# A change to a kernel

A Trainium2 kernel in Tile. Each change is traced through the code before it is run; then its result is given, and at the end why.

## The inputs

From the reference program:

~~~python
D_MODEL = 2048
BATCH = 1
SEQ = 256
DEPTH = 1
MEM_LEN = 256
XA_HEADS = 4
XA_HEAD_DIM = D_MODEL // XA_HEADS
MIX_WIDTH = D_MODEL
POOL_WIDTH = MIX_WIDTH // 2
POOL_WINDOWS = (2, 4, 8, 16)
POOL_GROUP = POOL_WIDTH // len(POOL_WINDOWS)
DN_HEAD_DIM = 128
DN_WIDTH = MIX_WIDTH - POOL_WIDTH
DN_HEADS = DN_WIDTH // DN_HEAD_DIM
DN_CONV = 4
DN_CHUNK = 64
IN_WIDTH = POOL_WIDTH + 4 * DN_WIDTH + 2 * DN_HEADS
D_FF = 256 * ((8 * D_MODEL // 3 + 255) // 256)
FFN_CONV = 3
EPS = 1e-6
kernel_name = "hybrid_pool_deltanet_memxattn_convglu"
_drawn_inputs = setup_inputs
def setup_inputs(seed: int = 0) -> dict:
    key = jax.random.key(seed)
    ks = jax.random.split(key, 32)
    f32 = jnp.float32
    def nrm(i, shape, scale):
        return jax.random.normal(ks[i], shape, f32) * scale
    def gain(i, shape):
        return 1.0 + 0.02 * jax.random.normal(ks[i], shape, f32)
    dt = jnp.exp(jax.random.uniform(ks[7], (DEPTH, DN_HEADS), f32) * (math.log(0.1) - math.log(0.001)) + math.log(0.001))
    return {
        "x": nrm(0, (BATCH, SEQ, D_MODEL), 1.0),
        "mem": nrm(1, (BATCH, MEM_LEN, D_MODEL), 1.0),
        "mix_norm_g": gain(2, (DEPTH, D_MODEL)),
        "w_in": nrm(3, (DEPTH, D_MODEL, IN_WIDTH), D_MODEL ** -0.5),
        "w_pool": nrm(4, (DEPTH, len(POOL_WINDOWS), POOL_GROUP, POOL_GROUP), POOL_GROUP ** -0.5),
        "pool_scale": gain(5, (DEPTH, POOL_WIDTH)),
        "dn_conv_w": nrm(6, (DEPTH, DN_CONV, 3 * DN_WIDTH), DN_CONV ** -0.5),
        "dn_a_log": jnp.log(jax.random.uniform(ks[8], (DEPTH, DN_HEADS), f32, 1.0, 16.0)),
        "dn_dt_bias": dt + jnp.log(-jnp.expm1(-dt)),
        "dn_norm_g": gain(9, (DEPTH, DN_HEAD_DIM)),
        "w_mix_out": nrm(10, (DEPTH, MIX_WIDTH, D_MODEL), MIX_WIDTH ** -0.5),
        "xa_norm_g": gain(11, (DEPTH, D_MODEL)),
        "mem_norm_g": gain(12, (D_MODEL,)),
        "w_xq": nrm(13, (DEPTH, D_MODEL, D_MODEL), D_MODEL ** -0.5),
        "w_xkv": nrm(14, (DEPTH, D_MODEL, 2 * D_MODEL), D_MODEL ** -0.5),
        "w_xo": nrm(15, (DEPTH, D_MODEL, D_MODEL), D_MODEL ** -0.5),
        "ffn_norm_g": gain(16, (DEPTH, D_MODEL)),
        "w_gate": nrm(17, (DEPTH, D_MODEL, D_FF), D_MODEL ** -0.5),
        "w_up": nrm(18, (DEPTH, D_MODEL, D_FF), D_MODEL ** -0.5),
        "ffn_conv_w": nrm(19, (DEPTH, FFN_CONV, D_FF), FFN_CONV ** -0.5),
        "ffn_conv_b": nrm(20, (DEPTH, D_FF), 0.01),
        "w_down": nrm(21, (DEPTH, D_FF, D_MODEL), D_FF ** -0.5),
        "final_norm_g": gain(22, (D_MODEL,)),
    }
def setup_inputs(seed=0):
    import zlib
    import numpy as np
    out = dict(_drawn_inputs(seed))
    spreads = {}
    factors = {'mix_norm_g': 3.383,
     'pool_scale': 5.008,
     'dn_norm_g': 6.902,
     'xa_norm_g': 8.0,
     'mem_norm_g': 8.0,
     'ffn_norm_g': 14.463,
     'ffn_conv_b': 39.477,
     'final_norm_g': 7.99}
    for name, (base, spread) in spreads.items():
        noise = np.random.default_rng([zlib.crc32(name.encode()), seed]).standard_normal(out[name].shape)
        drawn = base * np.exp(spread * noise) if base else spread * noise
        out[name] = __import__('jax').numpy.asarray(drawn.astype(out[name].dtype))
    for name, factor in factors.items():
        out[name] = (out[name] * factor).astype(out[name].dtype)
    return out
~~~

## The kernel

This version passes the check below. Parts that the changes do not touch are left out, as marked.

~~~python
from contextlib import ExitStack
import numpy as np
import concourse.bacc as bacc
import concourse.bass as bass
import concourse.tile as tile
from concourse import mybir
from concourse.bass_utils import run_bass_kernel_spmd
F32 = mybir.dt.float32
F32R = mybir.dt.float32r
AF = mybir.ActivationFunctionType
ALU = mybir.AluOpType
AX = mybir.AxisListType
NOSYNC = mybir.DependencyInfo(mybir.DependencyClass.NoSync, mybir.DependencyReason.DATA)
P = 128
D = 2048
T = 256
M = 256
KT = D // P
HEADS = 8
NFF = 44
EPS = 1e-6
PRM = {}
# ... lines 23 to 27 left out
NPRM = _n
CST = {}
# ... lines 30 to 33 left out
NCST = _n
def hybrid_trunk(ctx, tc, a, out):
    nc = tc.nc
    act, dve, pool, pe = nc.scalar, nc.vector, nc.gpsimd, nc.tensor
    per = ctx.enter_context(tc.tile_pool(name="per", bufs=1))
    pre = ExitStack()
    psg = pre.enter_context(tc.tile_pool(name="psg", bufs=3, space=bass.MemoryType.PSUM))
    psd = pre.enter_context(tc.tile_pool(name="psd", bufs=4, space=bass.MemoryType.PSUM))
    pss = pre.enter_context(tc.tile_pool(name="pss", bufs=1, space=bass.MemoryType.PSUM))
    st = pre.enter_context(tc.tile_pool(name="st", bufs=1, side="right"))
    small = [pss, "s", 1]
    def big(name, shape, dt):
        return per.tile(shape, dt, name=name, tag="big", bufs=3)
    def ev(name, n=T):
        return per.tile([P, n], F32, name=name, tag="ev", bufs=4)
    lanes = {}
    def job(lane, gen):
        lanes.setdefault(lane, []).append(gen)
    def advance(lane):
        while lanes.get(lane):
            try:
                next(lanes[lane][0])
                return
            except StopIteration:
                lanes[lane].pop(0)
    def pump(anchor):
        for lane in list(lanes):
            if lanes[lane]:
                with tc.issue_after(anchor.ins):
                    advance(lane)
    def drain(lane):
        while lanes.get(lane):
            advance(lane)
    prm = per.tile([P, NPRM], F32, name="prm")
    cst = per.tile([P, NCST], F32, name="cst")
    def pv(k, i=None, j=None):
        s, e = PRM[k]
        if i is None:
            return prm[:, s:e]
        return prm[:, s + i:s + (i + 1 if j is None else j)]
    def cv(k):
        s, e = CST[k]
        return cst[:, s:e]
    def split(hi, lo, src):
        act.copy(hi, src)
        return dve.tensor_tensor(lo, src, hi.bitcast(F32), ALU.subtract)
    def split_scaled(hi, lo, src, g):
        act.activation(hi, src, AF.Copy, scale=g)
        dve.scalar_tensor_tensor(lo, src, g, hi.bitcast(F32), ALU.mult, ALU.subtract)
    def load_raw(src, shape, name):
        r = st.tile(shape, F32, name=name, tag="raw", bufs=3)
        nc.sync.dma_start(r, src)
        return r
    last_split = [None]
    def wsplit(raw, n, name):
        shape = [P, n, raw.shape[2]]
        out_ = []
        for g in range(0, raw.shape[1], n):
            m = min(n, raw.shape[1] - g)
            hi = st.tile(shape, F32R, name=name + "h", tag="whi", bufs=4)
            lo = st.tile(shape, F32R, name=name + "l", tag="wlo", bufs=4)
            last_split[0] = split(hi[:, :m], lo[:, :m], raw[:, g:g + m])
            out_.append((hi, lo))
        return out_
    def unit(src, name, raw=None):
        if raw is None:
            raw = load_raw(src, [P, src.shape[1], P], name)
        gr = wsplit(raw, 8, name)
        return lambda k: (gr[k // 8][0][:, k % 8, :], gr[k // 8][1][:, k % 8, :])
    def gemm_part(ps, u, src, k0, n, tot):
        i = None
        for k in range(n):
# ... lines 106 to 117 left out
    def gemm(units, src, nks, name):
        ps = psg.tile([P, 512], F32, name=name, tag="g")
        k0 = 0
        for u, nk in zip(units, nks):
            gemm_part(ps, u, src, k0, nk, sum(nks))
            k0 += nk
        return ps
    def evac(ps, name):
        c = ev(name + "c")
        act.copy(c, ps[:, T:])
        o = ev(name + "m")
        dve.tensor_tensor(o, ps[:, :T], c, ALU.add)
        return o
    def colsum(ps, sqs):
        for t in range(2):
            for n, sq in enumerate(sqs):
                pe.matmul(ps[:, t:t + 1], sq[:, t * P:(t + 1) * P], cv("ones")[:, :1],
                          start=n == 0, stop=n == len(sqs) - 1)
    def rfinish(sums, r, rb, name):
        ms = per.tile([P, 2], F32, name=name + "ms")
        dve.tensor_scalar(ms, sums, 1.0 / D, EPS, ALU.mult, ALU.add)
        pool.tensor_tensor(r, ms, cv("half")[:, :2], ALU.pow)
# ... lines 140 to 143 left out
            dve.tensor_scalar(dg[:, t * P:(t + 1) * P], cv("ident"), r[:, t:t + 1], None, ALU.mult)
        yield
        pb = small[0].tile([P, 512], F32, name=name + "pb", tag=small[1], bufs=small[2])
        pe.matmul(pb[:, :T], cv("ones"), dg, start=True, stop=True)
        act.copy(rb, pb[:, :T])
    def rtiles(name, bcast=True):
        r = per.tile([P, 2], F32, name=name + "r")
        return r, per.tile([P, T], F32, name=name + "rb", tag="rb", bufs=2) if bcast else None
    def rnorm(sqs, name, bcast=True):
        r, rb = rtiles(name, bcast)
        def run():
            yield
            ps = small[0].tile([P, 512], F32, name=name + "ps", tag=small[1], bufs=small[2])
            colsum(ps, sqs)
            yield from rfinish(ps[:, :2], r, rb, name)
        return r, rb, run()
    with tc.tile_pool(name="dn", bufs=1, reuse_waits="tile") as dn:
        nc.sync.dma_start(prm, a["prm"])
        hT = big("hT", [P, KT, 2, T], F32R)
        xraw = [st.tile([P, 8, T], F32, name="xraw", tag="raw", bufs=3) for _ in range(2)]
        w0 = st.tile([P, KT, P], F32, name="w0", tag="raw", bufs=3)
        ba = dn.tile([P, KT, 16], F32, name="ba", tag="sq", bufs=1)
        def ld(dst, src, lo, hi):
            nc.sync.dma_start(dst[:, lo:hi], src[:, lo:hi])
        ld(xraw[0], a["xT"][0], 0, 2)
# ... lines 169 to 176 left out
        bah = dn.tile([P, KT, 16], F32R, name="bah", tag="C", bufs=2)
        bal = dn.tile([P, KT, 16], F32R, name="bal", tag="C", bufs=2)
        hsrc = lambda k: hT[:, k]
        bps = psg.tile([P, 512], F32, name="bps", tag="g")
        ps0 = psg.tile([P, 512], F32, name="in_k", tag="g")
        u0 = [None, None]
        def first(ps, kt, h, l):
            full = hT[:, kt].rearrange("p s t -> p (s t)")
            if kt == KT - 1:
                pe.matmul(ps[:, T:], l, hT[:, kt, 0, :], start=False, stop=False)
                pe.matmul(ps, h, full, start=False, stop=True)
            else:
                pe.matmul(ps, h, full, start=kt == 0, stop=False)
                pe.matmul(ps[:, T:], l, hT[:, kt, 0, :], start=False, stop=False)
        for c in range(4):
# ... lines 192 to 196 left out
            if c % 2 == 1:
                g = c // 2
                hi = st.tile([P, 8, P], F32R, name="w0h", tag="whi", bufs=4)
                lo = st.tile([P, 8, P], F32R, name="w0l", tag="wlo", bufs=4)
# ... lines 201 to 210 left out
        sm = lambda name: dn.tile([P, HEADS, 2], F32, name=name)
        beta, sbA, rsA, sbeA, negA = (sm(n) for n in ("beta", "sbA", "rsA", "sbeA", "negA"))
        fl = lambda t: t.rearrange("p h t -> p (h t)")
        eg = dn.tile([P, 2, HEADS, 2], F32, name="eg")
        egc, egs = eg[:, 0], eg[:, 1]
        Dm = [dn.tile([P, 4, P], F32, name=f"Dm{p}") for p in range(4)]
        last_exp = [None]
        def decays():
            bc = dn.tile([16, T], F32, name="bc", tag="xp", bufs=3)
# ... lines 220 to 222 left out
            lps = pss.tile([P, 512], F32, name="lps", tag="s")
            for t in range(2):
                pe.transpose(lps[:, t * 16:(t + 1) * 16], bc[:, t * P:(t + 1) * P], cv("ident")[0:16, 0:16])
            lg = dn.tile([P, 2, 16], F32, name="lg")
# ... lines 227 to 238 left out
            ea = dn.tile([P, 8], F32, name="ea")
# ... lines 240 to 258 left out
            mgr = dn.tile([P, P], F32R, name="mgr", tag="ktok", bufs=1)
# ... lines 260 to 262 left out
            gps = pss.tile([P, 512], F32, name="gps", tag="s")
# ... lines 264 to 267 left out
            for q in range(4):
                gm = dn.tile([P, 4, P], F32, name="gm", tag="sq", bufs=1)
                for i in range(4):
                    dve.tensor_scalar(gm[:, i, :], cv("mle"), ggf[:, q * 4 + i:q * 4 + i + 1], None, ALU.mult)
                gh, gl = (dn.tile([P, 4, P], F32R, name=n, tag="C", bufs=2) for n in ("gh", "gl"))
# ... lines 273 to 275 left out
                dps = psd.tile([P, 512], F32, name="dps", tag="d")
# ... lines 277 to 282 left out
        Yall = dn.tile([P, 16, P], F32, name="Yall")
        Y = [Yall[:, 4 * p:4 * p + 4] for p in range(4)]
        pool.memset(Yall, 0.0)
        kall = dn.tile([P, HEADS, T], F32, name="kall")
        pt = lambda name: psd.tile([P, 4, P], F32, name=name, tag="d")
        st4 = lambda name, tag=None, bufs=1: dn.tile([P, 4, P], F32, name=name, tag=tag or name, bufs=bufs)
        sm4 = lambda name: dn.tile([P, 4], F32, name=name, tag=name, bufs=2)
        junk = lambda: dn.tile([P, P], F32, name="junk", tag="vse", bufs=1)
        def conv_feature(ps, comp, h, dst, name):
            m = evac(ps, name)
            xp = dn.tile([P, T + 3], F32, name=name + "xp", tag="xp", bufs=3)
            pool.memset(xp[:, 0:3], 0.0)
            pool.tensor_tensor(xp[:, 3:], m, rxb, ALU.mult)
            base = (comp * HEADS + h) * 4
            act.activation(dst, xp[:, 0:T], AF.Copy, scale=pv("dn_conv", base))
            for k in range(1, 4):
                dve.scalar_tensor_tensor(dst, xp[:, k:k + T], pv("dn_conv", base + k), dst, ALU.mult, ALU.add)
        U = []
        def key_pair(p):
            if p % 2 == 0:
                U.append(dn.tile([P, 8, P], F32, name="U", tag="u4", bufs=2))
# ... lines 304 to 327 left out
            pool.tensor_tensor(fl(rsA)[:, c], kn, cv("half")[:, 8:12], ALU.pow)
            dve.tensor_tensor(fl(sbeA)[:, c], sb, fl(egs)[:, c], ALU.mult)
            yield
        scr = ctx.enter_context(tc.tile_pool(name="scr", bufs=1, space=bass.MemoryType.DRAM))
        inv_done = [False] * 4
        def inverses():
            us = scr.tile([P, 16, P], F32, name="us")
            for g in range(2):
                nc.sync.dma_start(us[:, g * 8:(g + 1) * 8, :], U[g])
            W = dn.tile([P, 16, 16], F32, name="W", tag="vse", bufs=1)
# ... lines 338 to 340 left out
            V = dn.tile([P, 16, 16], F32, name="V", tag="ktok", bufs=1)
            pool.memset(V, 0.0)
            pool.memset(V.rearrange("p r c -> p (r c)")[:, ::17], 1.0)
            for j in range(15):
                n, w = j + 1, 15 - j
                tmp = dn.tile([P, n, w], F32, name="tmp", tag="Zc", bufs=1)
# ... lines 347 to 349 left out
            vs_ = scr.tile([P, 16, 16], F32, name="vscr")
# ... lines 351 to 356 left out
            for p in range(4):
                u4 = U[p // 2][:, (p % 2) * 4:(p % 2) * 4 + 4]
                for l in range(2):
                    C = st4("C", "C", 2)
                    pool.tensor_tensor(C, u4, lvl[:, l].unsqueeze(1).to_broadcast([P, 4, P]), ALU.mult)
                    Z = st4("Z", "sq")
# ... lines 363 to 381 left out
                Zc = dn.tile([P, 4, 64], F32, name="Zc", tag="Zc", bufs=1)
                act.copy(Zc[0:64], zp[0:64, :, 0:64])
                yield
                qp = psd.tile([P, 4, 64], F32, name="qp6", tag="d")
# ... lines 386 to 389 left out
                pp_ = psd.tile([P, 4, 64], F32, name="pp6", tag="d")
# ... lines 391 to 394 left out
        def delta_pair(p, q2, v2, z2):
# ... lines 396 to 399 left out
            def more(n):
                if p == 3:
                    for _ in range(n):
                        yield
# ... lines 404 to 415 left out
            pool.tensor_tensor(sq_, qn, cv("half")[:, :4], ALU.pow)
# ... lines 417 to 425 left out
            R = st4("R")
            for j in range(4):
                act.activation(R[:, j], vps[:, j], AF.Copy, scale=rs[:, j:j + 1])
            kps = psd.tile([P, 512], F32, name="kps", tag="d")
            for i in range(2):
                pe.transpose(kps[:, i * P:(i + 1) * P], kp[:, i, 0:P], cv("ident"))
            kt_ = dn.tile([P, 2, P], F32, name="ktok", tag="ktok", bufs=1)
# ... lines 433 to 438 left out
            wps = psd.tile([P, 2, P], F32, name="wps", tag="d")
# ... lines 440 to 442 left out
            vse = dn.tile([P, 2, P], F32, name="vse", tag="vse", bufs=1)
# ... lines 444 to 449 left out
            sps = psd.tile([P, 2, P], F32, name="sps", tag="d")
            for i in range(2):
                pe.matmul(sps[:, i], kt_[:, i], vse[:, i], start=True, stop=True)
            S = dn.tile([P, 2, P], F32, name="S", tag="vse", bufs=1)
# ... lines 454 to 456 left out
            cps = psd.tile([P, 2, 2, P], F32, name="cps", tag="d")
# ... lines 458 to 460 left out
            qse = dn.tile([P, 2, P], F32, name="qse", tag="ktok", bufs=1)
# ... lines 462 to 468 left out
            w1 = psd.tile([P, 2, P], F32, name="w1", tag="d")
# ... lines 470 to 490 left out
            pool.tensor_tensor(f2, f1, cv("half")[:, :4], ALU.pow)
# ... lines 492 to 505 left out
        def pool_out(n, mx, wp):
            for _ in range(6 + n):
                yield
            for o_ in range(2):
                wu = lambda k: (wp[:, 0, k, o_ * P:(o_ + 1) * P], wp[:, 1, k, o_ * P:(o_ + 1) * P])
                ps = psd.tile([P, 512], F32, name="pool", tag="d")
# ... lines 512 to 518 left out
        def pool_group(n):
            wpr = load_raw(a["w_pool"][n], [P, 2, 256], "wp")
            wp = dn.tile([P, 2, 2, 256], F32R, name="wp", tag="u4", bufs=2)
            split(wp[:, 0], wp[:, 1], wpr)
            mx = [dn.tile([P, 2, T], F32R, name="mx", tag="C", bufs=2) for _ in range(2)]
            for c in range(2):
# ... lines 525 to 527 left out
                A = dn.tile([P, T + 16], F32, name="pA", tag="xp", bufs=3)
# ... lines 529 to 531 left out
                for l in range(n + 1):
                    s = 1 << l
                    lo = 2 * s - 1
                    B = dn.tile([P, T + 16], F32, name="pB", tag="xp", bufs=3)
# ... lines 536 to 540 left out
                m16 = dn.tile([P, 16], F32, name="m16", tag="m16", bufs=1)
# ... lines 542 to 547 left out
        def memory():
            mT = big("mT", [P, KT, 2, T], F32R)
            mbox.append(mT)
            msum = dn.tile([P, 2], F32, name="msum")
            for c in range(2):
# ... lines 553 to 565 left out
                ps = pss.tile([P, 512], F32, name="mps", tag="s")
# ... lines 567 to 583 left out
        for p in range(4):
            q2, v2, z2 = (dn.tile([P, 2, T], F32, name=n, tag=n, bufs=b) for n, b in (("q2", 2), ("v2", 1), ("z2", 2)))
# ... lines 586 to 590 left out
            for i in range(2):
                ps = gemm([unit(a["w_in"][32 + 2 * p + i], "wi")], hsrc, [KT], "in_z")
                m = evac(ps, "z")
                pool.tensor_tensor(z2[:, i, :], m, rxb, ALU.mult)
            if yT is None:
                yT = big("yT", [P, KT, 2, T], F32R)
            job("dp", delta_pair(p, q2, v2, z2))
            if p == 1:
                job("mem", memory())
        for n in range(4):
            pool_group(n)
        mT = mbox[0]
        KV = big("KV", [P, 2, 16, T], F32)
        Kt = KV[:, 0]
        Vt = KV[:, 1].rearrange("p a b -> p (a b)").rearrange("p (m d) -> p m d", m=2)
        for f in range(16):
            ps = gemm([unit(a["w_k"][f], "wk")], lambda k: mT[:, k], [KT], "kk")
            if f == 0:
                drain("mem")
            m = evac(ps, "k")
            pool.tensor_tensor(Kt[:, f, :], m, rmb, ALU.mult)
        for n in range(4):
            pvs = [psd.tile([P, 512], F32, name="pvs", tag="d") for _ in range(2)]
            for kg in range(4):
                raw = load_raw(a["w_v"][n, kg], [P, 4, 512], "wv")
                gr = wsplit(raw, 2, "wv")
                for k in range(4):
                    kt = kg * 4 + k
# ... lines 619 to 626 left out
            for m_ in range(2):
                act.activation(Vt[:, m_, n * 512:(n + 1) * 512], pvs[m_], AF.Copy, scale=rm[:, m_:m_ + 1])
        drain("dn")
        drain("dp")
        drain("pool")
    xp_ = ctx.enter_context(tc.tile_pool(name="xres", bufs=1, reuse_waits="tile"))
    xres = xp_.tile([P, KT, T], F32, name="xres")
    for c in range(2):
        nc.sync.dma_start(xres[:, c * 8:(c + 1) * 8, :], a["xT"][c])
    def residual(ps, f):
        first = dve.tensor_tensor(xres[:, f, :], ps[:, :T], xres[:, f, :], ALU.add)
        dve.tensor_tensor(xres[:, f, :], ps[:, T:], xres[:, f, :], ALU.add)
        return first
    def squared(f, sqa, name):
        if f == 0:
            act.activation(sqa, xres[:, f, :], AF.Square)
            return
        s = ev(name + "s")
        act.activation(s, xres[:, f, :], AF.Square)
        pool.tensor_tensor(sqa, sqa, s, ALU.add)
    def ssum(name, n=1):
        return [xp_.tile([P, T], F32, name=f"{name}{i}", tag=f"ssum{i}", bufs=1) for i in range(n)]
    sq2 = ssum("sq2")
    h2T = big("h2T", [P, KT, 2, T], F32R)
    for f in range(16):
        ps = gemm([unit(a["w_mix"][f], "wm")], lambda k: yT[:, k], [KT], "mix")
        residual(ps, f)
        squared(f, sq2[0], "mix")
        split_scaled(h2T[:, f, 0, :], h2T[:, f, 1, :], xres[:, f, :], pv("xa_g", f))
    r2, _, r2run = rnorm(sq2, "r2", False)
    job("r", r2run)
    JS, JP = (0,), (1, 2, 3)
    hps = []
    def scaled_rows(h, f, n):
        for i in range(n):
            act.activation(h[:, i, :], xres[:, f + i, :], AF.Copy, scale=pv("ffn_g", f + i))
        split(hps[0][:, 0, f:f + n], hps[0][:, 1, f:f + n], h)
    def stationary(f):
        if f == 0:
            hps.append(big("hP", [P, 2, KT, T], F32R))
            hps.append(big("hS", [P, 2, len(JS), 4, 2 * P], F32R))
        if f == 14:
            scaled_rows(hq.tile([P, 3, T], F32, name="hc", tag="hc", bufs=2), 12, 3)
# ... lines 670 to 672 left out
        h = hq.tile([P, 4, T], F32, name="hc", tag="hc", bufs=2)
        scaled_rows(h, f - 3, 4)
        if j not in JS:
            return
        a11, a12, a21, a22 = (h[:, k:k + 2, t * P:(t + 1) * P] for t in range(2) for k in (0, 2))
        ss = hq.tile([P, 4, 2, P], F32, name="ss", tag="ss", bufs=1)
        s5, s6, s7, s3 = (ss[:, w] for w in range(4))
        pool.tensor_tensor(s5, a21, a22, ALU.subtract)
        dve.tensor_tensor(s7, a11, a21, ALU.subtract)
        pool.tensor_tensor(s6, a11, s5, ALU.subtract)
        dve.tensor_tensor(s3, a12, s6, ALU.subtract)
        fl4 = ss.rearrange("p w k t -> p w (k t)")
        split(hps[1][:, 0, JS.index(j)], hps[1][:, 1, JS.index(j)], fl4)
    oT = big("oT", [P, KT, 2, T], F32R)
    with tc.tile_pool(name="xa", bufs=1, reuse_waits="tile") as xa:
        sc = xa.tile([P, 2], F32, name="sc")
        nsc = xa.tile([P, 2], F32, name="nsc")
        def attend(h, qh, ql):
            kf = Kt[:, h * 4:h * 4 + 4, :]
            kh, kl = (xa.tile([P, 4, M], F32R, name=n, tag=n, bufs=1) for n in ("kh", "kl"))
            split(kh, kl, kf)
            yield
            sps = psd.tile([P, 2, M], F32, name="scps", tag="d")
# ... lines 696 to 701 left out
            mxs = xa.tile([P, 2], F32, name="mxs", tag="mxs", bufs=2)
            dve.tensor_reduce(mxs, sps, AX.X, ALU.max)
            nb = xa.tile([P, 2], F32, name="nb", tag="nb", bufs=2)
            dve.tensor_tensor(nb, mxs, nsc, ALU.mult)
            e = xa.tile([P, 2, M], F32, name="e", tag="e", bufs=1)
            sums = xa.tile([P, 2], F32, name="sums", tag="sums", bufs=2)
            for t in range(2):
                act.activation(e[:, t], sps[:, t], AF.Exp, bias=nb[:, t:t + 1], scale=sc[:, t:t + 1],
                               accum_out=sums[:, t:t + 1])
            rsum = xa.tile([P, 2], F32, name="rsum", tag="rsum", bufs=2)
            dve.reciprocal(rsum, sums)
            for t in range(2):
                dve.tensor_scalar(e[:, t], e[:, t], rsum[:, t:t + 1], None, ALU.mult)
            vh, vl = (xa.tile([P, 2, 512], F32R, name=n, tag=n, bufs=1) for n in ("vh", "vl"))
            split(vh, vl, Vt[:, :, h * 512:(h + 1) * 512])
            yield
            yield
            tps = psd.tile([P, 2, T], F32, name="tps", tag="d")
# ... lines 720 to 722 left out
            ph, pl = (xa.tile([P, 2, T], F32R, name=n, tag=n, bufs=1) for n in ("ph", "pl"))
            split(ph, pl, tps)
            yield
            for d2 in range(2):
                ops = psd.tile([P, 2, T], F32, name="ops2", tag="d")
# ... lines 728 to 736 left out
        for h in range(4):
            qh, ql = (xa.tile([P, 4, T], F32R, name=n, tag=n, bufs=2) for n in ("qh", "ql"))
# ... lines 739 to 747 left out
        sq3 = ssum("sq3")
        osrc = lambda k: oT[:, k]
        head = []
        for f in range(3):
            u = unit(a["w_xo"][f], "wo")
            ps = psg.tile([P, 512], F32, name="xo", tag="g")
# ... lines 754 to 756 left out
        for f in range(3):
            u, ps = head[f]
            gemm_part(ps, lambda k: u(k + 12), osrc, 12, 4, KT)
            residual(ps, f)
            squared(f, sq3[0], "xo")
    hq = pre.enter_context(tc.tile_pool(name="hq", bufs=1, reuse_waits="tile"))
    for f in range(3):
        stationary(f)
    for f in range(3, 16):
        ps = gemm([unit(a["w_xo"][f], "wo")], osrc, [KT], "xo")
        added = residual(ps, f)
        if f < 15:
            squared(f, sq3[0], "xo")
            stationary(f)
    NB = NFF // 4
    hP, hS = hps
    pre.close()
    pm = ctx.enter_context(tc.tile_pool(name="pm", bufs=1, space=bass.MemoryType.PSUM, reuse_waits="tile"))
    small[:] = [pm, "t", 2]
    fp = ctx.enter_context(tc.tile_pool(name="ff", bufs=1, reuse_waits="tile"))
    ring = big("ring", [P, 8, 1024], F32)
    xspill = scr.tile([2, P, D], F32, name="xspill")
    aspill = scr.tile([NB, P, 4, T], F32, name="aspill")
    bank = lambda name: pm.tile([P, 512], F32, name=name, tag="m", bufs=6)
    turn = lambda name: pm.tile([P, 2, T], F32, name=name, tag="t", bufs=2)
    half = lambda t: slice(t * P, (t + 1) * P)
    def plain(t, k):
        return lambda j, i: (hP[:, 0, 4 * j + k + i, half(t)], hP[:, 1, 4 * j + k + i, half(t)])
    def mixed(w):
        return lambda j, i: (hS[:, 0, JS.index(j), w, half(i)], hS[:, 1, JS.index(j), w, half(i)])
    A11, A12, A21, A22 = (plain(t, k) for t in range(2) for k in (0, 2))
    S5, S6, S7, S3 = (mixed(w) for w in range(4))
    def product(ps, stat, j, w, first=False, last=False):
        for i in range(2):
            xh, xl = stat(j, i)
            wh, wl = w[0][:, i], w[1][:, i]
            pe.matmul(ps, xh, wh, start=first and i == 0, stop=False, skip_group_check=True)
            pe.matmul(ps, xh, wl, start=False, stop=False, skip_group_check=True)
            m = pe.matmul(ps, xl, wh, start=False, stop=last and i == 1, skip_group_check=True)
        pump(m)
    head_b = NB - 3
    acts = {}
    def rows_of_x():
        for q in range(8):
            t, n = q % 2, q // 2
            yield
            tp = pm.tile([P, 512], F32, name="xtp", tag="t", bufs=2)
            for i in range(4):
                pe.transpose(tp[:, half(i)], xres[:, 4 * n + i, half(t)], cv("ident"))
            xt = fp.tile([P, 512], F32, name="xt", tag="sg", bufs=2)
            act.copy(xt, tp)
            nc.sync.dma_start(xspill[t, :, n * 512:(n + 1) * 512], xt)
            yield
    def convolve(b, cg, cu):
        if b == head_b:
            ac = acts[b] = fp.tile([P, 4, 2, T], F32R, name="ac", tag="ac", bufs=1)
        else:
            af = acts[b] = fp.tile([P, 4, T], F32, name="af", tag="af", bufs=2)
        for p in range(2):
            yield
            gt, ut = turn("gt"), turn("ut")
            for ps, src in ((gt, cg), (ut, cu)):
                for i in range(2):
                    for t in range(2):
                        pe.transpose(ps[:, i, half(t)], src[t][:, half(2 * p + i)], cv("ident"))
            yield
            sg = fp.tile([P, 2, T], F32, name="sg", tag="sg", bufs=2)
            for i in range(2):
                f = 4 * b + 2 * p + i
                act.activation(sg[:, i], gt[:, i], AF.Identity, bias=pv("ffn_cb", f), scale=pv("ffn_cw", 3 * f + 2))
                for s in (1, 2):
                    dve.scalar_tensor_tensor(sg[:, i, s:], gt[:, i, :T - s], pv("ffn_cw", 3 * f + 2 - s), sg[:, i, s:],
                                             ALU.mult, ALU.add)
                yield
            act.activation(sg, sg, AF.Silu)
            yield
            s = slice(2 * p, 2 * p + 2)
            if b == head_b:
                dve.tensor_tensor(sg, ut, sg, ALU.mult)
                yield
                split(ac[:, s, 0], ac[:, s, 1], sg)
            else:
                dve.tensor_tensor(af[:, s], ut, sg, ALU.mult)
            yield
        if b < head_b:
            nc.sync.dma_start(aspill[b], af)
    raw = lambda b, j, w: fp.tile([P, 2, 512], F32, name="wr", tag="wr", bufs=6)
    def load(b, j, w):
        r = raw(b, j, w)
        nc.sync.dma_start(r, a["w_gu"][b, j, :, w])
        return r
    def last_row():
        squared(15, sq3[0], "xo")
        scaled_rows(fp.tile([P, 1, T], F32, name="h15", tag="sg", bufs=2), 15, 1)
        r3, _, run = rnorm(sq3, "r3", False)
        job("r", run)
        return r3
    def parts(src):
        h = fp.tile([P, 2, 512], F32R, name="wh", tag="wh", bufs=5)
        l = fp.tile([P, 2, 512], F32R, name="wl", tag="wl", bufs=5)
        cast[:] = [act.copy(h, src)]
        less[:] = [dve.tensor_tensor(l, src, h.bitcast(F32), ALU.subtract)]
        return h, l
    cast, less = [], []
    slot = [0]
    def sumtile():
        slot[0] += 1
        return ring[:, slot[0] % 8].rearrange("p (i c) -> p i c", i=2)
    def results():
        return [fp.tile([P, 512], F32, name=n, tag=n, bufs=1) for n in ("c11", "c12", "c21", "c22", "q1", "u2")]
    job("xr", rows_of_x())
    c11, c12, c21, c22, q1, u2 = results()
    for b in range(NB):
        b1, b3, b5, b6, b7 = (bank(n) for n in ("b1", "b3", "b5", "b6", "b7"))
        t2s, b21s = {}, {}
        for j in JS:
            f_, l_ = j == JS[0], j == JS[-1]
            b11, b22, b12 = load(b, j, 0), load(b, j, 2), load(b, j, 1)
            w11, w22 = parts(b11), parts(b22)
            if (b, j) == (0, 0):
                tc.add_manual_dep(added.ins, less[-1].ins.name, NOSYNC, reason="the last row's sums behind the first parts")
                with tc.issue_after(cast[-1].ins):
                    r3 = last_row()
            product(b1, A11, j, w11, first=f_)
            product(b3, S3, j, w22, first=f_)
            t1, t2, t3 = sumtile(), sumtile(), sumtile()
            dve.tensor_tensor(t1, b11, b12, ALU.add)
            product(b5, S5, j, parts(t1), first=f_, last=l_)
            dve.tensor_tensor(t2, t1, b22, ALU.add)
            product(b6, S6, j, parts(t2), first=f_, last=l_)
            dve.tensor_tensor(t3, b12, b22, ALU.add)
            product(b7, S7, j, parts(t3), first=f_)
            t2s[j] = t2
            b21s[j] = load(b, j, 3)
        if b == 0:
            drain("r")
        if b:
            c11, c12, c21, c22, q1, u2 = results()
        act.copy(q1, b1)
        dve.tensor_tensor(u2, b6, q1, ALU.subtract)
        dve.tensor_tensor(q1, b5, u2, ALU.add)
        dve.tensor_tensor(c22, q1, b7, ALU.subtract)
        b2 = bank("b2")
        for j in JP:
            f_, l_ = j == JP[0], j == JP[-1]
            w = parts(load(b, j, 1))
            product(b3, A11, j, w)
            product(b2, A21, j, w, first=f_)
            w = parts(load(b, j, 2))
            product(b3, A12, j, w, last=l_)
            product(b2, A22, j, w, last=l_)
            w = parts(load(b, j, 0))
            product(b1, A11, j, w)
            product(b7, A21, j, w)
            w = parts(load(b, j, 3))
            product(b1, A12, j, w)
            product(b7, A22, j, w)
        act.activation(c22, c22, AF.Copy, scale=r3[:, 1:2])
        act.activation(q1, q1, AF.Copy, scale=r3[:, 0:1])
        act.activation(u2, u2, AF.Copy, scale=r3[:, 1:2])
        dve.scalar_tensor_tensor(c12, b3, r3[:, 0:1], q1, ALU.mult, ALU.add)
        dve.scalar_tensor_tensor(c22, b2, r3[:, 1:2], c22, ALU.mult, ALU.add)
        for j in JS:
            l_ = j == JS[-1]
            product(b1, A12, j, parts(b21s[j]), last=l_)
            dve.tensor_tensor(t2s[j], t2s[j], b21s[j], ALU.add)
            product(b7, A22, j, parts(t2s[j]), last=l_)
        act.activation(c11, b1, AF.Copy, scale=r3[:, 0:1])
        dve.scalar_tensor_tensor(c21, b7, r3[:, 1:2], u2, ALU.mult, ALU.subtract)
        job("cv", convolve(b, (c11, c21), (c12, c22)))
    drain("xr")
    arow = big("arow", [P, head_b, 4, T], F32)
    for b in range(head_b):
        nc.sync.dma_start(arow[:, b], aspill[b])
        acts[b] = arow[:, b]
    aring = big("aring", [P, 4, 4, 2, T], F32R)
    fin = big("fin", [P, 3, D], F32)
    for t in range(2):
        nc.sync.dma_start(fin[:, t], xspill[t])
    nc.sync.dma_start(fin[:, 2], a["fin_row"])
    acc = {}
    def accs(n):
        for t in range(2):
            acc[t, n] = bank("acc") if n < 3 else pm.tile([P, 512], F32, name="acc", tag="t", bufs=2)
    accs(0)
    accs(1)
    blocks = [head_b, head_b + 1, *range(head_b), NB - 1]
    order = [b * 4 + i for b in blocks for i in range(4)]
    def both(n):
        b = blocks[n]
        s = aring[:, n % 4]
        split(s[:, :, 0], s[:, :, 1], acts[b])
        acts[b] = s
    def down(k, t, n, w, first, last):
        ah, al = (acts[k // 4][:, k % 4, s, half(t)] for s in range(2))
        wh, wl = (x[:, n % 2] for x in w)
        pe.matmul(acc[t, n], ah, wh, start=first, stop=False)
        pe.matmul(acc[t, n], ah, wl, start=False, stop=False)
        return pe.matmul(acc[t, n], al, wh, start=False, stop=last)
    def rows(k, c):
        rw = fp.tile([P, 2, 512], F32, name="wd", tag="wr", bufs=6)
        nc.sync.dma_start(rw, a["w_down"][k, :, c])
        return parts(rw)
    both(1)
    steps = [(k, c) for c in range(2) for k in order[:4]] + [(k, c) for k in order[4:-2] for c in range(2)]
    for m, (k, c) in enumerate(steps):
        if m == 4:
            drain("cv")
            accs(2)
            accs(3)
        n = blocks.index(k // 4)
        if k % 4 == 2 and c == 0 and 0 < n < NB - 1:
            both(n + 1)
        w = rows(k, c)
        for t in range(2):
            for n in (2 * c, 2 * c + 1):
                i = down(k, t, n, w, k == order[0], False)
            pump(i)
    late = [(k, [rows(k, c) for c in range(2)]) for k in order[-2:]]
    fs = xp_.tile([P, 64], F32, name="fs")
    ssq, msf, rf = fs[:, 0:8].rearrange("p (t n) -> p t n", t=2), fs[:, 8:10], fs[:, 10:12]
    def scaled(t, c, eng):
        if eng is act:
            act.activation(fin[:, t, c], fin[:, t, c], AF.Copy, scale=rf[:, t:t + 1])
        else:
            dve.tensor_scalar(fin[:, t, c], fin[:, t, c], rf[:, t:t + 1], None, ALU.mult)
    col = lambda n, m=1: slice(n * 512, (n + m) * 512)
    for t in range(2):
        for n in range(4):
            for k, w in late:
                down(k, t, n, w[n // 2], False, k == order[-1])
            c = col(n)
            i = dve.tensor_tensor(fin[:, t, c], acc[t, n], fin[:, t, c], ALU.add)
            junk = fp.tile([P, 512], F32, name="fj", tag="sg", bufs=2)
            s = act.activation(junk, fin[:, t, c], AF.Square, accum_out=ssq[:, t, n:n + 1])
            if t == 1 and n in (1, 2):
                with tc.issue_after(s.ins):
                    scaled(0, col(2 * n - 2), act)
                with tc.issue_after(i.ins):
                    scaled(0, col(2 * n - 1), dve)
                nc.sync.dma_start(out[0, :, col(2 * n - 2, 2)], fin[:, 0, col(2 * n - 2, 2)])
            if (t, n) != (1, 3):
                with tc.issue_after(i.ins):
                    dve.tensor_tensor(fin[:, t, c], fin[:, t, c], fin[:, 2, c], ALU.mult)
        dve.tensor_reduce(msf[:, t:t + 1], ssq[:, t], AX.X, ALU.add)
        dve.tensor_scalar(msf[:, t:t + 1], msf[:, t:t + 1], 1.0 / D, EPS, ALU.mult, ALU.add)
        pool.tensor_tensor(rf[:, t:t + 1], msf[:, t:t + 1], cv("half")[:, :1], ALU.pow)
    scaled(1, col(2), dve)
    dve.scalar_tensor_tensor(fin[:, 1, col(3)], fin[:, 1, col(3)], rf[:, 1:2], fin[:, 2, col(3)], ALU.mult, ALU.mult)
    scaled(1, col(0, 2), act)
    nc.sync.dma_start(out[1, :, col(2, 2)], fin[:, 1, col(2, 2)])
    nc.scalar.dma_start(out[1, :, col(0, 2)], fin[:, 1, col(0, 2)])
def _constants():
    i = np.arange(P)
    r, c = i[:, None], i[None, :]
    blocks = np.zeros((P, NCST), np.float32)
    def put(k, v):
        s, e = CST[k]
        blocks[:, s:e] = v
    put("ident", r == c)
    put("ones", 1.0)
    put("mle", r <= c)
    put("mgt", r > c)
    lv = []
    for s in (16, 32):
        lv.append((r // (2 * s) == c // (2 * s)) & (r // s % 2 == 0) & (c // s % 2 == 1))
    put("lvl", np.concatenate(lv, 1))
    inv = np.concatenate([1.0 / np.minimum(np.arange(1, 17), w) for w in (2, 4, 8, 16)])
    put("inv", inv[None, :])
    put("half", np.array([-0.5] * 8 + [0.5] * 8)[None, :])
    return blocks
def _layout(inp):
    g = {k: np.asarray(v) for k, v in inp.items()}
    c = np.ascontiguousarray
    feat = lambda w: c(w.reshape(KT, P, -1, P).transpose(2, 1, 0, 3))
    w_in = g["w_in"][0]
    xkv = g["w_xkv"][0]
# ... lines 1034 to 1062 left out
def kernel(**inputs):
    nc = bacc.Bacc("TRN2", target_bir_lowering=False, num_devices=1, dynamic_dma_scratch_size=1024)
    arrays = _layout(inputs)
    a = {k: nc.dram_tensor(f"in_{k}", v.shape, mybir.dt.from_np(v.dtype), kind="ExternalInput").ap()
         for k, v in arrays.items()}
    out = nc.dram_tensor("out_0_dram", (2, P, D), F32, kind="ExternalOutput").ap()
    with tile.TileContext(nc) as tc:
        with ExitStack() as ctx:
            hybrid_trunk(ctx, tc, a, out)
    r = run_bass_kernel_spmd(nc, [{f"in_{k}": v for k, v in arrays.items()}], core_ids=[0])
    o = r.results[0]["out_0_dram"]
    return np.ascontiguousarray(o.reshape(1, T, D))
~~~

## The check

Each version is built for the chip and then run in the instruction-level simulator with its race detector on. The run must end, and the outputs must be finite and agree with the reference within bounds. A version can fail by a data race, a semaphore race, a deadlock, NaN or inf, wrong values, a read of memory that it has not written, or a refusal by the build. The simulator fills memory that was never written with NaN and refuses most reads of bytes that still belong to an earlier tile. Tile gives a tile its slot at its first write; tiles of one tag take their slots in the order in which the code first writes them, while other ready work may be reordered; a deadlock over slots is found when the kernel is built.

## Change 1, to the kernel above

~~~diff
--- before.py
+++ after.py
@@ -655,7 +655,7 @@
         split_scaled(h2T[:, f, 0, :], h2T[:, f, 1, :], xres[:, f, :], pv("xa_g", f))
     r2, _, r2run = rnorm(sq2, "r2", False)
     job("r", r2run)
-    JS, JP = (0,), (1, 2, 3)
+    JS, JP = (0, 1), (2, 3)
     hps = []
     def scaled_rows(h, f, n):
         for i in range(n):
@@ -807,133 +807,162 @@
             act.copy(xt, tp)
             nc.sync.dma_start(xspill[t, :, n * 512:(n + 1) * 512], xt)
             yield
+    latest = {}
+    def seq(i):
+        e = i.ins.engine
+        if e in latest:
+            tc.add_manual_dep(i.ins, latest[e], NOSYNC, reason="in the order of the text")
+        latest[e] = i.ins.name
+        return i
     def convolve(b, cg, cu):
         if b == head_b:
             ac = acts[b] = fp.tile([P, 4, 2, T], F32R, name="ac", tag="ac", bufs=1)
         else:
             af = acts[b] = fp.tile([P, 4, T], F32, name="af", tag="af", bufs=2)
         for p in range(2):
-            yield
             gt, ut = turn("gt"), turn("ut")
             for ps, src in ((gt, cg), (ut, cu)):
                 for i in range(2):
                     for t in range(2):
-                        pe.transpose(ps[:, i, half(t)], src[t][:, half(2 * p + i)], cv("ident"))
+                        seq(pe.transpose(ps[:, i, half(t)], src[t][:, half(2 * p + i)], cv("ident")))
             yield
             sg = fp.tile([P, 2, T], F32, name="sg", tag="sg", bufs=2)
-            for i in range(2):
-                f = 4 * b + 2 * p + i
-                act.activation(sg[:, i], gt[:, i], AF.Identity, bias=pv("ffn_cb", f), scale=pv("ffn_cw", 3 * f + 2))
+            f = 4 * b + 2 * p
+            for i in range(2):
+                seq(act.activation(sg[:, i], gt[:, i], AF.Identity, bias=pv("ffn_cb", f + i),
+                                   scale=pv("ffn_cw", 3 * (f + i) + 2)))
+            yield
+            for i in range(2):
                 for s in (1, 2):
-                    dve.scalar_tensor_tensor(sg[:, i, s:], gt[:, i, :T - s], pv("ffn_cw", 3 * f + 2 - s), sg[:, i, s:],
-                                             ALU.mult, ALU.add)
-                yield
-            act.activation(sg, sg, AF.Silu)
+                    seq(dve.scalar_tensor_tensor(sg[:, i, s:], gt[:, i, :T - s], pv("ffn_cw", 3 * (f + i) + 2 - s),
+                                                 sg[:, i, s:], ALU.mult, ALU.add))
+                yield
+            seq(act.activation(sg, sg, AF.Silu))
             yield
             s = slice(2 * p, 2 * p + 2)
             if b == head_b:
-                dve.tensor_tensor(sg, ut, sg, ALU.mult)
-                yield
-                split(ac[:, s, 0], ac[:, s, 1], sg)
+                seq(dve.tensor_tensor(sg, ut, sg, ALU.mult))
+                yield
+                seq(act.copy(ac[:, s, 0], sg))
+                seq(dve.tensor_tensor(ac[:, s, 1], sg, ac[:, s, 0].bitcast(F32), ALU.subtract))
             else:
-                dve.tensor_tensor(af[:, s], ut, sg, ALU.mult)
-            yield
-        if b < head_b:
-            nc.sync.dma_start(aspill[b], af)
-    raw = lambda b, j, w: fp.tile([P, 2, 512], F32, name="wr", tag="wr", bufs=6)
-    def load(b, j, w):
-        r = raw(b, j, w)
-        nc.sync.dma_start(r, a["w_gu"][b, j, :, w])
-        return r
+                seq(dve.tensor_tensor(af[:, s], ut, sg, ALU.mult))
+                yield
+                if p == 1 and b < head_b:
+                    nc.sync.dma_start(aspill[b], af)
+            yield
     def last_row():
         squared(15, sq3[0], "xo")
         scaled_rows(fp.tile([P, 1, T], F32, name="h15", tag="sg", bufs=2), 15, 1)
         r3, _, run = rnorm(sq3, "r3", False)
         job("r", run)
         return r3
-    def parts(src):
+    def parts(src, put=lambda i: i):
         h = fp.tile([P, 2, 512], F32R, name="wh", tag="wh", bufs=5)
         l = fp.tile([P, 2, 512], F32R, name="wl", tag="wl", bufs=5)
-        cast[:] = [act.copy(h, src)]
-        less[:] = [dve.tensor_tensor(l, src, h.bitcast(F32), ALU.subtract)]
+        cast[:] = [put(act.copy(h, src))]
+        less[:] = [put(dve.tensor_tensor(l, src, h.bitcast(F32), ALU.subtract))]
         return h, l
     cast, less = [], []
-    slot = [0]
-    def sumtile():
-        slot[0] += 1
-        return ring[:, slot[0] % 8].rearrange("p (i c) -> p i c", i=2)
-    def results():
-        return [fp.tile([P, 512], F32, name=n, tag=n, bufs=1) for n in ("c11", "c12", "c21", "c22", "q1", "u2")]
+    raws, held, split_of, bk = {}, {}, {}, {}
+    ctile = lambda b, n: ring[:, 4 + 2 * (b % 2) + n // 2, (n % 2) * 512:(n % 2 + 1) * 512]
+    c11, c12, c21, c22 = (lambda b, n=n: ctile(b, n) for n in range(4))
+    KINDS = ("11", "22", "p1", "s3", "s1", "p2", "s2", "21", "p0", "p3", "s4")
+    USES = {"11": (("b1", A11),), "22": (("b3", S3),), "s3": (("b7", S7),), "s1": (("b5", S5),), "s2": (("b6", S6),),
+            "21": (("b1", A12),), "s4": (("b7", A22),), "p1": (("b3", A11), ("b2", A21)),
+            "p2": (("b3", A12), ("b2", A22)), "p0": (("b1", A11), ("b7", A21)), "p3": (("b1", A12), ("b7", A22))}
+    LAST = {"s1": "b5", "s2": "b6", "p2": ("b3", "b2"), "p3": "b1", "s4": "b7"}
+    plan = [(b, kind, j) for b in range(NB) for kind in KINDS for j in (JP if kind[0] == "p" else JS)]
+    NS = len(plan) // NB
+    def load(b, kind, j):
+        w = {"11": 0, "22": 2, "21": 3, "s3": 1}.get(kind, int(kind[1]) if kind[0] == "p" else None)
+        if w is None:
+            return
+        if kind == "11":
+            r = ring[:, 2 * (b % 2) + j].rearrange("p (i c) -> p i c", i=2)
+        else:
+            r = fp.tile([P, 2, 512], F32, name="wr", tag="wr", bufs=8)
+        raws[b, kind, j] = r
+        nc.sync.dma_start(r, a["w_gu"][b, j, :, w])
+    def prepare(b, kind, j):
+        t = raws[b, "11", j] if kind in ("s1", "s2", "s4") else raws[b, kind, j]
+        split_of[b, kind, j] = parts(t, seq)
+        if kind in ("11", "s2"):
+            nc.gpsimd.dma_start(t, a["w_gu"][b, j, :, 1 if kind == "11" else 3], accum_op=ALU.add)
+        if kind == "p1":
+            r = raws[b, "s3", j - 2]
+            seq(dve.tensor_tensor(r, r, raws[b, "22", j - 2], ALU.add))
+        if kind == "p2":
+            r = raws[b, "11", j - 2]
+            seq(dve.tensor_tensor(r, r, raws[b, "22", j - 2], ALU.add))
+    def multiply(b, kind, j):
+        w = split_of.pop((b, kind, j))
+        for n, (name, stat) in enumerate(USES[kind]):
+            begins = (b, name) not in bk
+            if begins:
+                bk[b, name] = bank(name)
+            ends = name in LAST.get(kind, ()) and j in (JS[-1], JP[-1])
+            product(bk[b, name], stat, j, w, begins, ends)
+    def combine(b, k):
+        o = lambda name: bk[b, name]
+        if k == 3:
+            held["q1"], held["u2"] = (fp.tile([P, 512], F32, name=n, tag=n, bufs=1) for n in ("q1", "u2"))
+            seq(act.copy(held["q1"], o("b1")))
+        q1, u2 = held.get("q1"), held.get("u2")
+        if k == 14:
+            seq(dve.tensor_tensor(u2, o("b6"), q1, ALU.subtract))
+            seq(dve.tensor_tensor(q1, o("b5"), u2, ALU.add))
+            seq(dve.tensor_tensor(c22(b), q1, o("b7"), ALU.subtract))
+        if k == 16:
+            for t, s in ((c22(b), 1), (q1, 0), (u2, 1)):
+                seq(act.activation(t, t, AF.Copy, scale=r3[:, s:s + 1]))
+        if k == 18:
+            seq(dve.scalar_tensor_tensor(c12(b), o("b3"), r3[:, 0:1], q1, ALU.mult, ALU.add))
+            seq(dve.scalar_tensor_tensor(c22(b), o("b2"), r3[:, 1:2], c22(b), ALU.mult, ALU.add))
+        if k == 21:
+            seq(act.activation(c11(b), o("b1"), AF.Copy, scale=r3[:, 0:1]))
+    def finish_block(b):
+        seq(dve.scalar_tensor_tensor(c21(b), bk[b, "b7"], r3[:, 1:2], held["u2"], ALU.mult, ALU.subtract))
+        return convolve(b, (c11(b), c21(b)), (c12(b), c22(b)))
+    AHEAD, LOADS = 4, 8
+    STAGES = (4, 6, 7, 8, 10, 12, 13, 15, 17, 18, 19, 21, 24, 25)
     job("xr", rows_of_x())
-    c11, c12, c21, c22, q1, u2 = results()
-    for b in range(NB):
-        b1, b3, b5, b6, b7 = (bank(n) for n in ("b1", "b3", "b5", "b6", "b7"))
-        t2s, b21s = {}, {}
-        for j in JS:
-            f_, l_ = j == JS[0], j == JS[-1]
-            b11, b22, b12 = load(b, j, 0), load(b, j, 2), load(b, j, 1)
-            w11, w22 = parts(b11), parts(b22)
-            if (b, j) == (0, 0):
-                tc.add_manual_dep(added.ins, less[-1].ins.name, NOSYNC, reason="the last row's sums behind the first parts")
-                with tc.issue_after(cast[-1].ins):
-                    r3 = last_row()
-            product(b1, A11, j, w11, first=f_)
-            product(b3, S3, j, w22, first=f_)
-            t1, t2, t3 = sumtile(), sumtile(), sumtile()
-            dve.tensor_tensor(t1, b11, b12, ALU.add)
-            product(b5, S5, j, parts(t1), first=f_, last=l_)
-            dve.tensor_tensor(t2, t1, b22, ALU.add)
-            product(b6, S6, j, parts(t2), first=f_, last=l_)
-            dve.tensor_tensor(t3, b12, b22, ALU.add)
-            product(b7, S7, j, parts(t3), first=f_)
-            t2s[j] = t2
-            b21s[j] = load(b, j, 3)
-        if b == 0:
+    convs = {}
+    for s in range(LOADS):
+        load(*plan[s])
+    for s in range(-AHEAD, len(plan)):
+        if s + LOADS + AHEAD < len(plan) and s + AHEAD >= 0:
+            load(*plan[s + LOADS + AHEAD])
+        if s == -AHEAD:
+            for q in range(LOADS, LOADS + AHEAD):
+                load(*plan[q])
+        if s + AHEAD < len(plan):
+            prepare(*plan[s + AHEAD])
+        if s == 1 - AHEAD:
+            tc.add_manual_dep(added.ins, less[-1].ins.name, NOSYNC, reason="the last row's sums behind the first parts")
+            with tc.issue_after(cast[-1].ins):
+                r3 = last_row()
+        if s < 0:
+            continue
+        b, k = s // NS, s % NS
+        if s == 16:
             drain("r")
-        if b:
-            c11, c12, c21, c22, q1, u2 = results()
-        act.copy(q1, b1)
-        dve.tensor_tensor(u2, b6, q1, ALU.subtract)
-        dve.tensor_tensor(q1, b5, u2, ALU.add)
-        dve.tensor_tensor(c22, q1, b7, ALU.subtract)
-        b2 = bank("b2")
-        for j in JP:
-            f_, l_ = j == JP[0], j == JP[-1]
-            w = parts(load(b, j, 1))
-            product(b3, A11, j, w)
-            product(b2, A21, j, w, first=f_)
-            w = parts(load(b, j, 2))
-            product(b3, A12, j, w, last=l_)
-            product(b2, A22, j, w, last=l_)
-            w = parts(load(b, j, 0))
-            product(b1, A11, j, w)
-            product(b7, A21, j, w)
-            w = parts(load(b, j, 3))
-            product(b1, A12, j, w)
-            product(b7, A22, j, w)
-        act.activation(c22, c22, AF.Copy, scale=r3[:, 1:2])
-        act.activation(q1, q1, AF.Copy, scale=r3[:, 0:1])
-        act.activation(u2, u2, AF.Copy, scale=r3[:, 1:2])
-        dve.scalar_tensor_tensor(c12, b3, r3[:, 0:1], q1, ALU.mult, ALU.add)
-        dve.scalar_tensor_tensor(c22, b2, r3[:, 1:2], c22, ALU.mult, ALU.add)
-        for j in JS:
-            l_ = j == JS[-1]
-            product(b1, A12, j, parts(b21s[j]), last=l_)
-            dve.tensor_tensor(t2s[j], t2s[j], b21s[j], ALU.add)
-            product(b7, A22, j, parts(t2s[j]), last=l_)
-        act.activation(c11, b1, AF.Copy, scale=r3[:, 0:1])
-        dve.scalar_tensor_tensor(c21, b7, r3[:, 1:2], u2, ALU.mult, ALU.subtract)
-        job("cv", convolve(b, (c11, c21), (c12, c22)))
+        if k == 1 and b:
+            convs[b - 1] = finish_block(b - 1)
+        for c in (b - 1, b - 2):
+            if c in convs and k + NS * (b - 1 - c) in STAGES:
+                next(convs[c])
+        combine(b, k)
+        multiply(*plan[s])
+    for _ in convs[NB - 2]:
+        pass
+    job("cv", finish_block(NB - 1))
     drain("xr")
     arow = big("arow", [P, head_b, 4, T], F32)
     for b in range(head_b):
         nc.sync.dma_start(arow[:, b], aspill[b])
         acts[b] = arow[:, b]
     aring = big("aring", [P, 4, 4, 2, T], F32R)
-    fin = big("fin", [P, 3, D], F32)
-    for t in range(2):
-        nc.sync.dma_start(fin[:, t], xspill[t])
-    nc.sync.dma_start(fin[:, 2], a["fin_row"])
     acc = {}
     def accs(n):
         for t in range(2):
@@ -954,7 +983,7 @@
         pe.matmul(acc[t, n], ah, wl, start=False, stop=False)
         return pe.matmul(acc[t, n], al, wh, start=False, stop=last)
     def rows(k, c):
-        rw = fp.tile([P, 2, 512], F32, name="wd", tag="wr", bufs=6)
+        rw = fp.tile([P, 2, 512], F32, name="wd", tag="wr", bufs=8)
         nc.sync.dma_start(rw, a["w_down"][k, :, c])
         return parts(rw)
     both(1)
@@ -967,6 +996,11 @@
         n = blocks.index(k // 4)
         if k % 4 == 2 and c == 0 and 0 < n < NB - 1:
             both(n + 1)
+            if n == NB - 2:
+                fin = big("fin", [P, 3, D], F32)
+                for t in range(2):
+                    nc.sync.dma_start(fin[:, t], xspill[t])
+                nc.sync.dma_start(fin[:, 2], a["fin_row"])
         w = rows(k, c)
         for t in range(2):
             for n in (2 * c, 2 * c + 1):
~~~

### Trace

1. The diff, hunk by hunk.
- `JS, JP = (0, 1), (2, 3)`: moves j=1 to the seven-product scheme. Touches `hS` and the weight sums.
- `seq`: NoSync edges per engine. `convolve` loses its leading yields and stores `af` inside the loop.
- `load` and `parts` are changed, `sumtile` and `results` removed; `raws`, `split_of`, `bk`, `held` are new. "wr" goes from 6 to 8 slots. "11" loads and the c tiles live in `ring`. Sums partly use `nc.gpsimd.dma_start(..., accum_op=ALU.add)`.
- The block loop becomes a pipeline over `plan`, with convolutions on `STAGES`.
- `fin` moves into the down loop; the "wr" count in `rows` follows.

2. Plan indices. Seven kinds run over two js of JS and four p kinds over two of JP, so NS = 14 + 8 = 22 and the plan has 242 entries. Per block: 11 at 0,1; 22 at 2,3; p1 at 4,5; s3 at 6,7; s1 at 8,9; p2 at 10,11; s2 at 12,13; 21 at 14,15; p0 at 16,17; p3 at 18,19; s4 at 20,21.

3. Does `hS` hold j=1? Its shape is [P,2,2,4,256] F32R = 16 KiB, inside the 32 KiB "big" slot. `JS.index(j)` gives 0 and 1. `stationary` returns for `j not in JS`; its three lines choosing j are left out. Rows 4 to 7 exist by f=7, before any product.

4. Do the weight sums keep their values? Old: t1=w0+w1, t2=t1+w2, t3=w1+w2, t4=t2+w3. New: "11" is split, then the DMA adds w1. "s1" splits it at index 8. `prepare` of p2 at 10 and 11 adds raw 22, "s2" splits at 12, the DMA adds w3, and "s4" splits at 20. For t3, p1 at 4 and 5 adds raw 22 into the w1 tile, which s3 splits at 6. Each sum follows the previous split of the same bytes.

5. Could the signs of the weights need a different layout for j=1? `_layout` is partly left out, so the algebra is tested. With s5=a21-a22, s6=a11-s5, s7=a11-a21, s3=a12-s6 and all sums plus, the scheme works for w0, w3 positive and w1, w2 negated. The JP forms `A11*w1+A12*w2` and `A21*w1+A22*w2` then give the same negated c12 and c22. Both schemes need one sign set, so j can move.

6. Is the accumulating DMA legal? The Trainium skill's DMA page permits accumulate only from GpSimd, which this is; there is no cast, and 1024 elements per partition stay below 2048. The same page warns that an accumulate beside another access of the same bytes loses writes. Here the load, both split reads and the DMA name one tile region, and Tile supplies waits for these RAW, WAR and WAW pairs. No second writer lies outside that tracking. The scratch of 1024 bytes gives 64 16-byte entries per partition row; one run per partition over 16 engines makes 8 runs per engine, so one transfer fits.

7. The prologue. `load(*plan[s])` covers 0 to 7. At s=-4, plan[8] (s1) loads nothing, then q=8..11 loads p2 for j=2,3. At s=-2 and s=-1, `s + LOADS + AHEAD` is 10 and 11, so both p2 tiles load again. `raws` points at the second copies. The first copies have only their DMA as accessor, so their slots come back on completion: redundant, but the bytes read are right.

8. "wr" slots. A block allocates 14 tiles. The load of 21 at s=2 precedes, in text, the last read of raw 22 at s=6. Does this cycle? Consumers up to p2 need at most 22, 22, p1, p1, s3, s3, p2, p2: eight tiles in order, and p1 and s3 are freed on the way. Nothing before p2 needs the 21 tile, so its DMA only waits.

9. wh and wl: five slots. Preparing s+4 leaves s to s+3 unreleased, four, plus the new one. It waits only on `multiply` of s-1, earlier in text. `seq` edges point backward too.

10. `added` now waits for the split of plan[1], read from `ring`. Its "big" slot comes from `oT`, last read by the f=15 matmuls, which do not wait for `added`. The chain has no loop. The job "r" starts at s=-3 and `drain("r")` at s=16 precedes `combine` 16.

11. PSUM. A block opens b1, b3, b2, b7, b5, b6: six, tag bufs=6. b5 and b6 free after combine 14, b3 and b2 after 18, b1 after 21, b7 at the next k=1. The next b1 at k=0 finds a freed slot, and b7 opens at k=6. `begins` is true once per (b, name), and start holds only for i==0, so bits clear once per bank. Combine 3 reads b1 after 0,1; combine 14 reads b7 holding only s3; c12 and c22 read at 18 after p2; c11 at 21 after p3. `LAST` strings match only their own names. Each DVE operation has one PSUM tensor input.

12. `ring` overlap. "11" uses 2*(b%2)+j, slots 0 to 3; c tiles use 4 to 7. Block 2's load of slot 0 happens at s=32, after s4 of block 0 was split at s=16. c22 of block b+2 is written at its k=14, after conv b ended at its k=3. u2's last read at k=1 precedes the new q1 and u2 at k=3 and 14.

13. Yields. Per p: transposes, Identity, two taps, Silu, product, end: seven, fourteen in all. STAGES has 14 entries, the last two (24, 25) falling at k=2,3 of the following block. The fourteenth `next` reaches the `aspill` store. The next conv begins at k=4, after `ut` was read at k=2, so two "t" slots suffice. Conv 9 gets twelve calls in block 10, the rest from the `for`.

14. Tail. hP, hS and `ring` hold "big". Conv 10 keeps `ring` until `drain("cv")` at m=4. arow and aring take hP and hS; fin is first written at n=9 in the loop, after aring, so the down matmuls never wait on `ring`. n=9 is reached with c=0 for block 7, and fin is read only afterwards. acts[10] exists before both(10).

15. Space in ff: wr gains 8 KiB (24 to 32), results drop from 12 to 4 KiB; the total stays 96 KiB.

16. Weighing. No fault follows from the printed lines. The riskiest new access is the GpSimd accumulate into `ring`, closed by the order in `prepare` (`parts(t, seq)` before the DMA on the same tile region). Residual doubt lies in the builder's treatment of that DMA and in slot order at the switch of pools. The forecast is that it passes.

Verdict before the run: it passes the check (chance of passing: 79 in 100).

### Result

The version passed the check. It also gave the right result on a Trainium2 chip.

## Why change 1 passed

A near version read memory that it had not written, or went out of bounds:

~~~text
RuntimeError: Attempt to read data for sbuf tensor af_11444 (id: 1847) accessed memory that's potentially conflicting with
  - af_10346 (line 821, 
~~~

From that version to this one:

~~~diff
--- before.py
+++ after.py
@@ -955,4 +955,6 @@
         combine(b, k)
         multiply(*plan[s])
+    for _ in convs[NB - 2]:
+        pass
     job("cv", finish_block(NB - 1))
     drain("xr")
~~~

The easiest place to break was the end of the second-last convolution. `convolve` yields seven times per `p`, so it needs fourteen calls. `STAGES` has fourteen entries, but 24 and 25 fall at k=2 and 3 of the block after next. For `convs[NB - 2]`, which is block 9, that block does not exist. Block 10 gives it twelve calls, and the twelfth ends after the second `AF.Silu`. The write `af[:, s]` for `p` = 1 belongs to the thirteenth. `for _ in convs[NB - 2]: pass` runs the rest before `both(1)`, which splits all of `acts[9]`, since `blocks[1]` is `head_b + 1` = 9.

The near version differs only by lacking that loop. Half of block 9's `af` is then never written, and its slot still holds an older `af`, because the tag has `bufs=2`. The message fits: a read of `af_11444` met bytes of `af_10346`. It names the pair of tiles; that the reader is the split in `both(1)` is likely. The rule that a read of an earlier tile's bytes is refused comes from the stated checker behaviour and the message.

The accumulating DMAs are kept right by the waits that Tile supplies from the order of the text in `prepare`: each tile is split by `parts(t, seq)` before the DMA adds to it.

The trace in hindsight. Step 13 decided it: fourteen yields, twelve calls in block 10, "the rest from the `for`". It did not follow what a missing `for` would leave unwritten, and step 16 ranked the accumulating DMA as riskier. One slip is in step 8: "the last read of raw 22 at s=6" holds for j=0; the j=1 tile is read by p2 at plan index 11, prepared at s=7. The order argument stands. Step 3 rested on left-out `stationary` lines, and the descriptor count in step 6 on a guess. Step 5 reached the right end by a needless supposition: no printed line shows `w1` and `w2` negated, and none need be. Multiplied out, the printed products and sums give `A11*w1+A12*w2`, `A21*w1+A22*w2` and `A21*w0+A22*w3` for any weights, the same forms as for JP, so `j` can move without regard to the left-out `_layout`. The pass settles, for the build, the doubled p2 loads of step 7 and the slot order; the chip's right result settles the accumulating DMA for this run.

To carry over. When a generator is advanced at fixed stages of a pipelined loop, count its yields against the calls it really gets in the last blocks, and find the line that runs the remainder before its tile is read.
